# Mixer gates and the two attention projections computed feature-major, so the merged rows reach the output projection without transposes

A Trainium2 kernel in raw Bass, reviewed for correctness before it was run.

## The reference

~~~python
import math
import jax, jax.numpy as jnp
from jax import lax
import numpy as np
D_MODEL = 1024
BATCH = 1
SEQ = 256
DEPTH = 1
HEAD_DIM = 64
N_HEADS_SB = 8
N_HEADS_MOBA = 8
D_SB = N_HEADS_SB * HEAD_DIM
D_MOBA = N_HEADS_MOBA * HEAD_DIM
SB_Q_BLOCK = 128
MOBA_BLOCK = 256
MOBA_TOPK = 3
MOBA_Q_CHUNK = 16
REL_BUCKETS = 32
REL_MAX_DIST = 128
N_EXPERTS = 32
TOP_K = 4
D_EXPERT = D_MODEL
SWIGLU_LIMIT = 7.0
SWIGLU_ALPHA = 1.702
RMS_EPS = 1e-6
IN_SPLIT_POINTS = (D_SB, 2 * D_SB, 3 * D_SB, 3 * D_SB + D_MOBA, 3 * D_SB + 2 * D_MOBA, 3 * D_SB + 3 * D_MOBA, 3 * D_SB + 3 * D_MOBA + D_MODEL)
D_IN_PROJ = 3 * D_SB + 3 * D_MOBA + 2 * D_MODEL
kernel_name = "hybrid_stickbreak_moba_moe_block"
def rmsnorm(x, g):
    xf = x.astype(jnp.float32)
    var = jnp.mean(xf * xf, axis=-1, keepdims=True)
    return (xf * lax.rsqrt(var + RMS_EPS)).astype(x.dtype) * g
def split_heads(t, n_heads):
    B, S, _ = t.shape
    return t.reshape(B, S, n_heads, HEAD_DIM).transpose(0, 2, 1, 3)
def merge_heads(t):
    B, H, S, dh = t.shape
    return t.transpose(0, 2, 1, 3).reshape(B, S, H * dh)
def rel_bucket(dist):
    n = jnp.maximum(dist, 0)
    max_exact = REL_BUCKETS // 2
    nf = jnp.maximum(n, 1).astype(jnp.float32)
    large = max_exact + (jnp.log(nf / max_exact) / math.log(REL_MAX_DIST / max_exact)
                         * (REL_BUCKETS - max_exact)).astype(jnp.int32)
    large = jnp.minimum(large, REL_BUCKETS - 1)
    return jnp.where(n < max_exact, n, large)
def stick_breaking_attention(q, k, v):
    B, H, S, dh = q.shape
    nq = S // SB_Q_BLOCK
    qb = q.reshape(B, H, nq, SB_Q_BLOCK, dh).transpose(2, 0, 1, 3, 4)
    key_pos = jnp.arange(S)
    scale = 1.0 / math.sqrt(dh)
    def block(args):
        i, qi = args
        q_pos = i * SB_Q_BLOCK + jnp.arange(SB_Q_BLOCK)
        z = jnp.einsum('bhqd,bhkd->bhqk', qi, k).astype(jnp.float32) * scale
        causal = key_pos[None, :] < q_pos[:, None]
        log_keep = jnp.where(causal, -jax.nn.softplus(z), 0.0)
        tail = lax.cumsum(log_keep, axis=3, reverse=True) - log_keep
        a = jnp.where(causal, jnp.exp(jax.nn.log_sigmoid(z) + tail), 0.0)
        return jnp.einsum('bhqk,bhkd->bhqd', a.astype(v.dtype), v)
    out = lax.map(block, (jnp.arange(nq), qb))
    return out.transpose(1, 2, 0, 3, 4).reshape(B, H, S, dh)
_gather_blocks = jax.vmap(jax.vmap(lambda blk, idx: blk[idx]))
def moba_attention(q, k, v, rel_bias):
    B, H, S, dh = q.shape
    L = MOBA_BLOCK
    n_blk = -(-S // L)
    pad = n_blk * L - S
    kp = jnp.pad(k, ((0, 0), (0, 0), (0, pad), (0, 0)))
    vp = jnp.pad(v, ((0, 0), (0, 0), (0, pad), (0, 0)))
    k_blocks = kp.reshape(B, H, n_blk, L, dh)
    v_blocks = vp.reshape(B, H, n_blk, L, dh)
    k_mean = jnp.mean(k_blocks.astype(jnp.float32), axis=3)
    k_sel = min(MOBA_TOPK, n_blk)
    scale = 1.0 / math.sqrt(dh)
    C = MOBA_Q_CHUNK
    nq = S // C
    qc = q.reshape(B, H, nq, C, dh).transpose(2, 0, 1, 3, 4)
    offs = jnp.arange(L)
    rel_t = rel_bias.T
    head_idx = jnp.arange(H)[:, None, None, None]
    def chunk(args):
        i, qi = args
        q_pos = i * C + jnp.arange(C)
        own_blk = (i * C) // L
        gs = jnp.einsum('bhqd,bhnd->bhqn', qi.astype(jnp.float32), k_mean)
        past = jnp.arange(n_blk) < own_blk
        gs = jnp.where(past[None, None, None, :], gs, -jnp.inf)
        _, top = lax.top_k(gs, k_sel)
        sel_valid = top < own_blk
        kg = _gather_blocks(k_blocks, top)
        vg = _gather_blocks(v_blocks, top)
        s_past = jnp.einsum('bhqd,bhqmld->bhqml', qi, kg).astype(jnp.float32) * scale
        dist_past = q_pos[None, None, :, None, None] - (top[..., None] * L + offs)
        bias_past = rel_t[head_idx, rel_bucket(dist_past)]
        s_past = jnp.where(sel_valid[..., None], s_past + bias_past, -jnp.inf)
        k_own = lax.dynamic_slice_in_dim(k_blocks, own_blk, 1, axis=2)[:, :, 0]
        v_own = lax.dynamic_slice_in_dim(v_blocks, own_blk, 1, axis=2)[:, :, 0]
        s_own = jnp.einsum('bhqd,bhld->bhql', qi, k_own).astype(jnp.float32) * scale
        dist_own = q_pos[:, None] - (own_blk * L + offs)[None, :]
        bias_own = rel_t[:, rel_bucket(dist_own)]
        s_own = jnp.where((dist_own >= 0)[None, None], s_own + bias_own[None], -jnp.inf)
        scores = jnp.concatenate([s_past.reshape(B, H, C, k_sel * L), s_own], axis=-1)
        p = jax.nn.softmax(scores, axis=-1).astype(v.dtype)
        p_past = p[..., :k_sel * L].reshape(B, H, C, k_sel, L)
        p_own = p[..., k_sel * L:]
        return (jnp.einsum('bhqml,bhqmld->bhqd', p_past, vg)
                + jnp.einsum('bhql,bhld->bhqd', p_own, v_own))
    out = lax.map(chunk, (jnp.arange(nq), qc))
    return out.transpose(1, 2, 0, 3, 4).reshape(B, H, S, dh)
def moe_ffn(x, w_router, b_router, w_gate_up, b_gate_up, w_down, b_down):
    B, S, D = x.shape
    xt = x.reshape(B * S, D)
    logits = (xt @ w_router + b_router).astype(jnp.float32)
    top_val, top_idx = lax.top_k(logits, TOP_K)
    top_w = jax.nn.softmax(top_val, axis=-1)
    gates = jnp.sum(jax.nn.one_hot(top_idx, N_EXPERTS, dtype=jnp.float32) * top_w[..., None], axis=1)
    def expert_step(acc, params):
        wgu, bgu, wd, bd, g = params
        hgu = xt @ wgu + bgu
        gate = jnp.minimum(hgu[:, :D_EXPERT], SWIGLU_LIMIT)
        up = jnp.clip(hgu[:, D_EXPERT:], -SWIGLU_LIMIT, SWIGLU_LIMIT)
        y = ((up + 1.0) * (gate * jax.nn.sigmoid(SWIGLU_ALPHA * gate))) @ wd + bd
        return acc + g[:, None].astype(y.dtype) * y, None
    acc, _ = lax.scan(expert_step, jnp.zeros_like(xt), (w_gate_up, b_gate_up, w_down, b_down, gates.T))
    return acc.reshape(B, S, D)
def setup_inputs(seed: int = 0) -> dict:
    key = jax.random.key(seed)
    ks = jax.random.split(key, 15)
    f32 = jnp.float32
    nrm = lambda k, shape, s: jax.random.normal(k, shape, f32) * s
    return {
        "x": nrm(ks[0], (BATCH, SEQ, D_MODEL), 1.0),
        "norm_mix_g": 1.0 + nrm(ks[1], (DEPTH, D_MODEL), 0.02),
        "w_in": nrm(ks[2], (DEPTH, D_MODEL, D_IN_PROJ), D_MODEL ** -0.5),
        "w_proj_sb": nrm(ks[3], (DEPTH, D_SB, D_MODEL), D_SB ** -0.5),
        "w_proj_moba": nrm(ks[4], (DEPTH, D_MOBA, D_MODEL), D_MOBA ** -0.5),
        "w_out": nrm(ks[5], (DEPTH, D_MODEL, D_MODEL), D_MODEL ** -0.5),
        "rel_bias": nrm(ks[6], (REL_BUCKETS, N_HEADS_MOBA), 0.5),
        "norm_ffn_g": 1.0 + nrm(ks[7], (DEPTH, D_MODEL), 0.02),
        "w_router": nrm(ks[8], (DEPTH, D_MODEL, N_EXPERTS), D_MODEL ** -0.5),
        "b_router": nrm(ks[9], (DEPTH, N_EXPERTS), 0.01),
        "w_gate_up": nrm(ks[10], (DEPTH, N_EXPERTS, D_MODEL, 2 * D_EXPERT), D_MODEL ** -0.5),
        "b_gate_up": nrm(ks[11], (DEPTH, N_EXPERTS, 2 * D_EXPERT), 0.02),
        "w_down": nrm(ks[12], (DEPTH, N_EXPERTS, D_EXPERT, D_MODEL), D_EXPERT ** -0.5),
        "b_down": nrm(ks[13], (DEPTH, N_EXPERTS, D_MODEL), 0.02),
        "norm_final_g": 1.0 + nrm(ks[14], (D_MODEL,), 0.02),
    }
def reference(x, norm_mix_g, w_in, w_proj_sb, w_proj_moba, w_out, rel_bias, norm_ffn_g,
              w_router, b_router, w_gate_up, b_gate_up, w_down, b_down, norm_final_g):
    h = x
    for l in range(DEPTH):
        xn = rmsnorm(h, norm_mix_g[l])
        proj = xn @ w_in[l]
        q_sb, k_sb, v_sb, q_mb, k_mb, v_mb, g_sb, g_mb = jnp.split(proj, IN_SPLIT_POINTS, axis=-1)
        y_sb = stick_breaking_attention(split_heads(q_sb, N_HEADS_SB), split_heads(k_sb, N_HEADS_SB),
                                        split_heads(v_sb, N_HEADS_SB))
        y_mb = moba_attention(split_heads(q_mb, N_HEADS_MOBA), split_heads(k_mb, N_HEADS_MOBA),
                              split_heads(v_mb, N_HEADS_MOBA), rel_bias)
        merged = (jax.nn.sigmoid(g_sb) * (merge_heads(y_sb) @ w_proj_sb[l])
                  + jax.nn.sigmoid(g_mb) * (merge_heads(y_mb) @ w_proj_moba[l]))
        h = h + merged @ w_out[l]
        hn = rmsnorm(h, norm_ffn_g[l])
        h = h + moe_ffn(hn, w_router[l], b_router[l], w_gate_up[l], b_gate_up[l], w_down[l], b_down[l])
    return rmsnorm(h, norm_final_g)
_drawn_inputs = setup_inputs
def setup_inputs(seed=0):
    import zlib
    import numpy as np
    out = dict(_drawn_inputs(seed))
    spreads = {}
    factors = {'b_gate_up': 5.383, 'b_down': 6.134, 'norm_final_g': 2.876}
    for name, (base, spread) in spreads.items():
        noise = np.random.default_rng([zlib.crc32(name.encode()), seed]).standard_normal(out[name].shape)
        drawn = base * np.exp(spread * noise) if base else spread * noise
        out[name] = __import__('jax').numpy.asarray(drawn.astype(out[name].dtype))
    for name, factor in factors.items():
        out[name] = (out[name] * factor).astype(out[name].dtype)
    return out
~~~

## The kernel before

This version passed the check below.

Parts that the change does not touch are left out, as marked.

~~~python
from contextlib import ExitStack
import numpy as np
import concourse.bass as bass
from concourse import mybir
ALU = mybir.AluOpType
ACT = mybir.ActivationFunctionType
F32 = mybir.dt.float32
BF16 = mybir.dt.bfloat16
I32 = mybir.dt.int32
U32 = mybir.dt.uint32
AX_X = mybir.AxisListType.X
P = 128
HEAD_DIM = 64
REL_MAX_DIST = 128
TOP_K = 4
SWIGLU_LIMIT = 7.0
SWIGLU_ALPHA = 1.702
RMS_EPS = 1e-6
MASKED = -1.0e30
SLOTS = 64
def bucket_rows(buckets, width):
    dist = np.arange(width) - (P - 1)
# ... lines 23 to 26 left out
    bucket = np.where(n < exact, n, large)
    rows = (np.arange(buckets)[:, None] == bucket[None, :]) & (dist >= 0)[None, :]
    return rows.astype(np.float32)
def hybrid_layer(nc, x, norm_mix_g, w_in, w_proj_sb, w_proj_moba, w_out, rel_bias, norm_ffn_g,
                 w_router, b_router, w_gate_up, b_gate_up, w_down, b_down, norm_final_g,
                 bucket_onehot, out):
    D = x.shape[2]
    T = x.shape[1]
    NT = T // P
    KD = D // P
    HSB = w_proj_sb.shape[1] // HEAD_DIM
    HMB = w_proj_moba.shape[1] // HEAD_DIM
    NH = HSB + HMB
    HALF = D // 2
    E = w_router.shape[2]
    BUCKETS = rel_bias.shape[0]
    UW = bucket_onehot.shape[1]
    SCALE = HEAD_DIM ** -0.5
    RING = 12
    SLOT = 2 * D
    CH = 512
    NCH = w_in.shape[2] // CH
    TRI = 3 * P
    assert NT == 2 and KD == 8 and HSB == 8 and HMB == 8 and NCH == 10 and E == 32 and CH == HALF
    Q_SB, K_SB, V_SB, Q_MB, K_MB, V_MB = range(6)
    units = [("T", Q_SB, j) for j in range(4)] + [("T", K_SB, j) for j in range(4)]
    units += [("N", V_SB, t) for t in range(NT)]
    lead = len(units)
    first_fill = [("T", Q_MB, j) for j in range(4)] + [("T", K_MB, j) for j in range(4)]
    first_fill += [("N", c, t) for c in range(6, NCH) for t in range(NT)]
    second_fill = {3: ("N", V_MB, 0), 6: ("N", V_MB, 1)}
    fill_at, second_at = {}, {}
    for p in range(NH // 2):
        for s in (2 * p, 2 * p + 1):
            fill_at[s] = len(units)
            units.append(first_fill[s])
        for s in (2 * p, 2 * p + 1):
            if s in second_fill:
                second_at[s] = len(units)
                units.append(second_fill[s])
    unit_no = {u: n for n, u in enumerate(units)}
    NU = len(units)
    PLACE = {c: c % 6 for c in range(NCH)}
    LAST_UNIT = {c: max(n for n, u in enumerate(units) if u[1] == c) for c in range(NCH)}
    ctx = ExitStack()
    with ctx:
        def sb(name, shape, dt=F32):
            return ctx.enter_context(nc.sbuf_tensor(name, shape, dt))
        def sem(name):
            return ctx.enter_context(nc.semaphore(name))
        bank = [ctx.enter_context(nc.psum_tensor(f"bank{i}", [P, 512], F32)) for i in range(8)]
        z_bank = [bank[2], bank[3], bank[4], bank[7]]
        o_bank = [bank[5], bank[6]]
        PAIRS = NH // 2
        SB_PAIRS = HSB // 2
        ring = sb("ring", [P, RING, SLOT])
        resid = sb("resid", [P, NT, D])
        scaled = sb("scaled", [P, NT, D])
        colsT = sb("colsT", [P, KD, T])
        qkT = sb("qkT", [P, 16, T])
        values = sb("values", [P, NT, D])
        gates = sb("gates", [P, NT, 2 * D])
        bias = sb("bias", [P, HMB, T])
        yT = sb("yT", [P, NH // 2, T])
        att_a = sb("att_a", [P, 2, TRI])
        att_e = sb("att_e", [P, 2, TRI])
# ... lines 93 to 110 left out
        gcol = sb("gcol", [P, 2 * KD])
        stat = sb("stat", [P, 64])
        rel_sb = sb("rel_sb", [BUCKETS, HMB])
        b_rout = sb("b_rout", [P, E])
        mx = sb("mx", [P, 2, 2])
        nmx = sb("nmx", [P, 2, 2])
        rs = sb("rs", [P, 2, 2])
        rr = sb("rr", [P, 2, 2])
        rout = sb("rout", [P, NT, E])
        selb = sb("selb", [P, NT, E], BF16)
        gate_w = sb("gate_w", [P, NT, E])
        pick = sb("pick", [P, NT, E])
        rank = sb("rank", [P, NT, E])
        share = sb("share", [P, NT, E])
        top = sb("top", [P, NT, 8])
        cnt_i = sb("cnt_i", [P, 1], I32)
        cnt_f = sb("cnt_f", [P, 1])
        pieces = [qkT[:, 4 * i:4 * i + 4, :].bitcast(BF16).rearrange("p a b -> p (a b)")
                  .rearrange("p (t d) -> p t d", t=NT) for i in range(3)]
        gate_t = gates[:, 0, 0:CH]
        sig_t = gates[:, 0, CH:2 * CH]
        up_t = gates[:, 0, 2 * CH:3 * CH]
        h_t = gates[:, 0, 3 * CH:4 * CH]
        y_t = gates[:, 1, 0:CH]
        xeT = gates[:, 1, CH:2 * CH].rearrange("p (k s) -> p k s", k=KD)
        hT = gates[:, 1, 2 * CH:3 * CH].rearrange("p (c s) -> p c s", c=4)
        gateT = yT[0:E, 0, :]
        hot_sb = att_w[0:BUCKETS, 0, :]
        u_sb = att_e[0:HMB, 0, :]
        bdown_sb = bias[0:E, 0:4, :].rearrange("p a b -> p (a b)")
        res2 = values[:, :, :]
        hT_raw = scaled[:, :, :].rearrange("p t d -> p (t d)").rearrange("p (k n) -> p k n", k=KD)
        u_dram = nc.dram_tensor("u_scratch", (HMB, UW), F32, kind="Internal").ap()
        def chunk_w(c):
            u = PLACE[c]
# ... lines 146 to 154 left out
        late_in = sem("late_in")
        chunk_in = [sem(f"chunk_in{c}") for c in range(NCH)]
        proj_in = sem("proj_in")
        wout_in = sem("wout_in")
# ... lines 159 to 242 left out
        def _(sp):
            xt = x[0].rearrange("(t p) d -> p t d", p=P)
            def load_chunk(c):
                sp.dma_start(chunk_w(c), w_in[0].rearrange("(k p) n -> p k n", p=P)[:, :, c * CH:(c + 1) * CH]
                             ).then_inc(chunk_in[c], 16)
            sp.dma_start(resid[:, 0, :], xt[:, 0, :]).then_inc(x_in, 16)
            sp.dma_start(resid[:, 1, :], xt[:, 1, :]).then_inc(x_in2, 16)
            sp.dma_start(grow[0:KD, :], norm_mix_g[0].rearrange("(k p) -> k p", p=P)).then_inc(small_in, 16)
            sp.dma_start(grow[KD:2 * KD, :], norm_ffn_g[0].rearrange("(k p) -> k p", p=P)).then_inc(small_in, 16)
            sp.dma_start(rel_sb[:, :], rel_bias).then_inc(small_in, 16)
            sp.dma_start(hot_sb[:, :], bucket_onehot).then_inc(small_in, 16)
            for c in range(6):
                load_chunk(c)
            for c in range(6, NCH):
                sp.wait_ge(unit_ps, LAST_UNIT[c - 6] + 1)
                load_chunk(c)
            for c, w, src in ((4, wp_sb, w_proj_sb), (5, wp_mb, w_proj_moba)):
                sp.wait_ge(unit_ps, LAST_UNIT[c] + 1)
                sp.dma_start(w, src[0].rearrange("(k p) n -> p k n", p=P)).then_inc(proj_in, 16)
            sp.wait_ge(unit_ps, LAST_UNIT[7] + 1)
            sp.dma_start(wo_sb, w_out[0].rearrange("(k p) n -> p k n", p=P)).then_inc(wout_in, 16)
            gu = w_gate_up[0].rearrange("e (k p) n -> e k p n", p=P)
            dn = w_down[0].rearrange("e (k c p) n -> e k p c n", p=P, c=2)
            def load_slot(e, s):
                if s < KD:
                    src = gu[e, s] if isinstance(e, int) else gu[bass.ds(e, 1), s].rearrange("o p n -> p (o n)")
                    sp.dma_start(ring[:, s, :], src).then_inc(slot_in[s], 16)
                else:
                    dst = ring[:, s, :].rearrange("p (c n) -> p c n", c=2)
                    src = (dn[e, s - KD] if isinstance(e, int)
                           else dn[bass.ds(e, 1), s - KD].rearrange("o p c n -> p (o c) n"))
                    sp.dma_start(dst, src).then_inc(slot_in[s], 16)
            for s in (4, 5, 6, 7):
                if s == 4:
                    sp.wait_ge(unit_ps, LAST_UNIT[9] + 1)
                load_slot(0, s)
            sp.wait_ge(out_ps, 8)
            for s in (8, 9, 10, 11):
                load_slot(0, s)
            sp.wait_ge(out_ps, 12)
            for s in (0, 1, 2, 3):
                load_slot(0, s)
            def load_gate_up(e, done, first=0):
                for k in range(first, KD):
                    sp.wait_ge(gu_used, (e + done) * KD + (k + 1 - KD))
                    load_slot(e, k)
            def load_down(e, done):
                for q in range(RING - KD):
                    sp.wait_ge(dn_used, (e + done) * (RING - KD) + (q + 1 - RING + KD))
                    load_slot(e, KD + q)
            def experts(done):
                load_gate_up(1, done)
                with sp.Fori(1, E - 1) as e:
                    load_gate_up(e + 1, done)
                    load_down(e, done)
# ... lines 298 to 302 left out
            experts(0)
            more_passes(sp, another_pass)
            sp.wait_ge(out_rd, 1)
            sp.dma_start(out[0].rearrange("(t p) d -> p t d", p=P)[:, 0, :], scaled[:, 0, :]).then_inc(out_done, 16)
            sp.wait_ge(out_rd, 2)
            sp.dma_start(out[0].rearrange("(t p) d -> p t d", p=P)[:, 1, :], scaled[:, 1, :]).then_inc(out_done, 16)
            sp.wait_ge(out_done, 32)
        @block.gpsimd
        def _(pool):
            steps = [0]
            def link(ins):
                steps[0] += 1
                ins.then_inc(pool_step, 1)
                pool.wait_ge(pool_step, steps[0])
            link(nc.gpsimd.memset(ident[:, :], 0.0))
            nc.gpsimd.affine_select(out=ident[:, :], in_=ident[:, :], compare_op=ALU.not_equal, fill=1.0, base=0,
                                    pattern=[[-1, P]], channel_multiplier=1).then_inc(consts, 1)
            nc.gpsimd.memset(neg_one[:, :], -1.0).then_inc(consts, 1)
            link(nc.gpsimd.memset(neg_tri[:, :], -1.0))
            nc.gpsimd.affine_select(out=neg_tri[:, :], in_=neg_tri[:, :], compare_op=ALU.is_ge, fill=0.0, base=0,
                                    pattern=[[-1, P]], channel_multiplier=1).then_inc(consts, 1)
            nc.gpsimd.memset(ones_bf[:, :], 1.0).then_inc(consts2, 1)
            link(nc.gpsimd.memset(before[:, :], 1.0))
            nc.gpsimd.affine_select(out=before[:, :], in_=before[:, :], compare_op=ALU.is_gt, fill=0.0, base=0,
                                    pattern=[[1, P]], channel_multiplier=-1).then_inc(consts2, 1)
# ... lines 328 to 378 left out
        def _(act):
            steps = [0]
            def link(ins):
                steps[0] += 1
                ins.then_inc(act_step, 1)
                act.wait_ge(act_step, steps[0])
            def columns(n, first_bank, g0):
                for k in (2, 3, 6, 7):
                    act.wait_ge(trans_ps, n * KD + 2 * (k // 2) + 2)
                    src = bank[first_bank + k // 2][:, (k % 2) * T:(k % 2) * T + T]
                    scale = 1.0 if g0 is None else gcol[:, g0 + k:g0 + k + 1]
                    nc.scalar.activation(colsT[:, k, :], src, ACT.Copy, scale=scale).then_inc(cols_act, 1)
            def squares(t, col):
                nc.scalar.activation(scaled[:, t, :], resid[:, t, :], ACT.Square,
                                     accum_out=stat[:, col + t:col + t + 1]).then_inc(ssq, 1)
            act.wait_ge(consts, 1)
            nc.scalar.activation(stat[:, 59:60], ident[:, 0:1], ACT.Sqrt)
            for t, arrived in enumerate((x_in, x_in2)):
                act.wait_ge(arrived, 16)
                squares(t, 0)
            act.wait_ge(rms_var, 1)
            nc.scalar.activation(stat[:, 4:6], stat[:, 2:4], ACT.Sqrt).then_inc(rms_std, 1)
            act.wait_ge(gcol_rd, 1)
            columns(0, 2, 0)
            for a in range(3):
                act.dma_start(gates[a * E:(a + 1) * E, 0, :], b_gate_up[0]).then_inc(late_in, 16)
            act.dma_start(router_w[:, :, :], w_router[0].rearrange("(k p) e -> p k e", p=P)).then_inc(late_in, 16)
            act.dma_start(b_rout[:, :], b_router.to_broadcast([P, E])).then_inc(late_in, 16)
            act.dma_start(gfin[:, :], norm_final_g.rearrange("(o d) -> o d", o=1).to_broadcast([P, D])
                          ).then_inc(late_in, 16)
            def evacuate(u):
                kind, c, j = units[u]
                act.wait_ge(unit_ps, u + 1)
                src = bank[u % 2]
                if kind == "T":
                    row = {Q_SB: 0, K_SB: 4, Q_MB: 8, K_MB: 12}[c] + j
                    dst, src = qkT[:, row, :], src[:, 0:T]
                    scale = SCALE if c in (Q_SB, Q_MB) else 1.0
                elif c in (V_SB, V_MB):
                    dst, src, scale = values[:, j, (c == V_MB) * CH:(c == V_MB) * CH + CH], src[:, :], 1.0
                else:
                    if c == 6 and j == 0:
                        act.wait_ge(bgu_rd, 1)
                    dst, src, scale = gates[:, j, (c - 6) * CH:(c - 5) * CH], src[:, :], 1.0
                nc.scalar.activation(dst, src, ACT.Copy, scale=scale).then_inc(unit_rd, 1)
            for u in range(lead):
                evacuate(u)
            def mark(ins):
                steps[0] += 1
                ins.then_inc(act_step, 1)
                return steps[0]
            for p in range(PAIRS + 1):
                if p >= 1:
                    act.wait_ge(mid_ps, p)
                    if p >= 2:
                        act.wait_ge(pv_ps, p - 1)
                    for b in range(2):
                        z = z_bank[(2 * (p - 1) + b) % 4][:, 0:TRI]
                        if p - 1 < SB_PAIRS:
                            nc.scalar.activation(att_w[:, b, :], z, ACT.Exp).then_inc(weight_raw, 1)
                        else:
                            nc.scalar.activation(att_w[:, b, :], z, ACT.Copy).then_inc(probT_rd, 1)
                if p < SB_PAIRS:
# ... lines 442 to 448 left out
                    small = []
                    for b in range(2):
                        act.wait_ge(act_step, absd[b])
                        small.append(mark(nc.scalar.activation(att_e[:, b, :], att_a[:, b, :], ACT.Exp, scale=-1.0)))
                    for b in range(2):
                        act.wait_ge(act_step, small[b])
                        nc.scalar.activation(att_e[:, b, :], att_e[:, b, :], ACT.Ln, bias=1.0).then_inc(ln_rd, 1)
                elif p < PAIRS:
                    for b in range(2):
                        act.wait_ge(score_rd, 2 * (p - SB_PAIRS) + b + 1)
                        for q, (c0, c1) in enumerate(((0, P), (P, TRI))):
                            nc.scalar.activation(att_s[:, b, c0:c1], att_s[:, b, c0:c1], ACT.Exp,
                                                 bias=nmx[:, b, q:q + 1], accum_out=rs[:, b, q:q + 1]
                                                 ).then_inc(prob_raw, 1)
                if p < PAIRS:
                    evacuate(fill_at[2 * p])
                    evacuate(fill_at[2 * p + 1])
                for s in (2 * p, 2 * p + 1):
                    if s in second_at:
                        evacuate(second_at[s])
            act.wait_ge(unit_rd, NU)
            for t in range(NT):
                nc.scalar.activation(gates[:, t, :], gates[:, t, :], ACT.Sigmoid).then_inc(sigm_rd, 1)
            act.wait_ge(pv_ps, PAIRS)
            act.dma_start(bdown_sb, b_down[0]).then_inc(late_in, 16)
            columns(1, 4, None)
            nc.scalar.activation(stat[:, 58:59], stat[:, 6:7], ACT.Sqrt)
            def square_part(n):
                act.wait_ge(hres_rd, n + 1)
                nc.scalar.activation(gates[:, 0, n * CH:(n + 1) * CH], resid[:, n // 2, n % 2 * CH:(n % 2 + 1) * CH],
                                     ACT.Square, accum_out=stat[:, 8 + n:9 + n]).then_inc(ssq, 1)
            def turned(n):
                act.wait_ge(turn_ps, n + 1)
                k, t = 4 * (n % 2) + 2, n // 2
                nc.scalar.activation(hT_raw[:, k:k + 2, t * P:(t + 1) * P],
                                     bank[5 + 2 * (n % 2)][:, 0:2 * P].rearrange("p (k n) -> p k n", k=2), ACT.Copy
                                     ).then_inc(turn_a, 1)
            def root(t):
                act.wait_ge(rms_var, 2 + t)
                nc.scalar.activation(stat[:, 14 + t:15 + t], stat[:, 12 + t:13 + t], ACT.Sqrt, scale=1.0 / D
                                     ).then_inc(rms_std, 1)
            def first_piece(t, cols):
                act.wait_ge(rstd_rd, t + 1)
                nc.scalar.activation(pieces[0][:, t, cols], resid[:, t, cols], ACT.Copy, scale=stat[:, 32 + t:33 + t]
                                     ).then_inc(piece_rd, 1)
            def next_piece(i, t, cols, left, done):
# ... lines 495 to 531 left out
            def gate_sigmoid(g):
                act.wait_ge(gate_rd, g + 1)
                nc.scalar.activation(sig_t, gate_t, ACT.Sigmoid, scale=SWIGLU_ALPHA).then_inc(sig_rd, 1)
            def expert_rows(g):
                act.wait_ge(dn_used, g * (RING - KD) + (RING - KD))
# ... lines 537 to 554 left out
            act.wait_ge(rms_var, 4)
            nc.scalar.activation(stat[:, 24:26], stat[:, 22:24], ACT.Sqrt).then_inc(rms_std, 1)
        @block.vector
        def _(dve):
            steps = [0]
            V = nc.vector
            def link(ins):
                steps[0] += 1
                ins.then_inc(dve_step, 1)
# ... lines 564 to 570 left out
            def scale_rows(col):
                for t in range(NT):
                    V.tensor_scalar(scaled[:, t, :], resid[:, t, :], stat[:, col + 6 + t:col + 7 + t], None, ALU.mult
                                    ).then_inc(scaled_rd, 1)
            def columns(n, first_bank, g0):
                for k in (0, 1, 4, 5):
                    dve.wait_ge(trans_ps, n * KD + 2 * (k // 2) + 2)
                    src = bank[first_bank + k // 2][:, (k % 2) * T:(k % 2) * T + T]
                    if g0 is None:
                        V.tensor_copy(colsT[:, k, :], src).then_inc(cols_rd, 1)
                    else:
                        V.tensor_scalar(colsT[:, k, :], src, gcol[:, g0 + k:g0 + k + 1], None, ALU.mult
# ... lines 583 to 593 left out
            whole, rest = gates[0:3 * E, 0, :], gates[0:3 * E, 1, :]
            link(V.tensor_copy(bgu[:, :], whole))
            link(V.tensor_tensor(rest, whole, bgu[:, :], ALU.subtract))
            link(V.tensor_copy(bgu[E:2 * E, :], gates[E:2 * E, 1, :]))
            link(V.tensor_copy(bgu[2 * E:3 * E, :], gates[2 * E:3 * E, 1, :]))
            link(V.tensor_tensor(gates[2 * E:3 * E, 0, :], gates[2 * E:3 * E, 1, :], bgu[2 * E:3 * E, :],
                                 ALU.subtract))
            V.tensor_copy(bgu[2 * E:3 * E, :], gates[2 * E:3 * E, 0, :]).then_inc(bgu_rd, 1)
            V.tensor_tensor(router_w[:, :, :], router_w[:, :, :],
                            gcol[:, KD:2 * KD].rearrange("p (k o) -> p k o", o=1).to_broadcast([P, KD, E]), ALU.mult
                            ).then_inc(gain_rd, 1)
            dve.wait_ge(bias_in, 16)
            for p in range(PAIRS + 1):
                if p < SB_PAIRS:
                    dve.wait_ge(z_ps, p + 1)
                    if p >= 1:
                        dve.wait_ge(mid_ps, p)
                    for b in range(2):
                        dve.wait_ge(ln_rd, 2 * p + b + 1)
                        V.scalar_tensor_tensor(out=att_s[:, b, :], in0=z_bank[(2 * p + b) % 4][:, 0:TRI], scalar=0.0,
                                               in1=att_e[:, b, :], op0=ALU.max, op1=ALU.add).then_inc(softplus, 1)
                elif p < PAIRS:
                    dve.wait_ge(z_ps, p + 1)
                    dve.wait_ge(mid_ps, p)
                    for b in range(2):
                        h = 2 * (p - SB_PAIRS) + b
                        z = z_bank[(2 * p + b) % 4]
                        V.tensor_tensor(att_s[:, b, 0:P], z[:, 0:P], bias[:, h, P - 1::-1], ALU.add)
                        link(V.tensor_tensor(att_s[:, b, P:TRI], z[:, P:TRI], bias[:, h, ::-1], ALU.add))
                        V.reduce_max(mx[:, b, 0:1], att_s[:, b, 0:P], AX_X)
                        link(V.reduce_max(mx[:, b, 1:2], att_s[:, b, P:TRI], AX_X))
                        V.tensor_scalar(nmx[:, b, :], mx[:, b, :], -1.0, None, ALU.mult).then_inc(score_rd, 1)
                    for b in range(2):
                        h = 2 * (p - SB_PAIRS) + b
                        dve.wait_ge(prob_raw, 2 * (h + 1))
                        link(V.reciprocal(rr[:, b, :], rs[:, b, :]))
                        for q, (c0, c1) in enumerate(((0, P), (P, TRI))):
                            V.tensor_scalar(att_s[:, b, c0:c1], att_s[:, b, c0:c1], rr[:, b, q:q + 1], None, ALU.mult
                                            ).then_inc(prob_rd, 1)
                if p >= 1:
                    pair = p - 1
                    dve.wait_ge(pv_ps, pair + 1)
                    V.tensor_copy(yT[:, pair, :], o_bank[pair % 2][:, 0:T]).then_inc(pv_rd, 1)
            dve.wait_ge(sigm_rd, NT)
            for m in range(2):
                for t in range(NT):
                    for c in range(2):
                        n = 4 * m + 2 * t + c
                        dve.wait_ge(out_ps, n + 1)
                        g = gates[:, t, m * D + c * CH:m * D + (c + 1) * CH]
                        link(V.tensor_tensor(g, g, bank[n % 4][:, :], ALU.mult))
                        if m == 0:
                            V.tensor_copy(stat[:, 60:61], stat[:, 6:7]).then_inc(merged, 1)
                        else:
                            V.tensor_tensor(scaled[:, t, c * CH:(c + 1) * CH], gates[:, t, c * CH:(c + 1) * CH], g,
                                            ALU.add).then_inc(merged, 1)
            columns(1, 4, None)
            def add_rows(n):
                dve.wait_ge(out_ps, 8 + n + 1)
                part = resid[:, n // 2, n % 2 * CH:(n % 2 + 1) * CH]
                V.tensor_tensor(part, part, bank[n][:, :], ALU.add).then_inc(hres_rd, 1)
            def turned(n):
                dve.wait_ge(turn_ps, n + 1)
                k, t = 4 * (n % 2), n // 2
                V.tensor_copy(hT_raw[:, k:k + 2, t * P:(t + 1) * P],
                              bank[4 + 2 * (n % 2)][:, 0:2 * P].rearrange("p (k n) -> p k n", k=2)).then_inc(turn_d, 1)
            def spread(t):
                dve.wait_ge(ssq, 2 + 2 * (t + 1))
                V.scalar_tensor_tensor(out=stat[:, 12 + t:13 + t], in0=stat[:, 8 + 2 * t:9 + 2 * t], scalar=D * RMS_EPS,
                                       in1=stat[:, 9 + 2 * t:10 + 2 * t], op0=ALU.add, op1=ALU.add).then_inc(rms_var, 1)
                dve.wait_ge(rms_std, 2 + t)
                V.reciprocal(stat[:, 32 + t:33 + t], stat[:, 14 + t:15 + t]).then_inc(rstd_rd, 1)
            def choose(t):
                dve.wait_ge(logit_ps, t + 1)
                dve.wait_ge(rstd_rd, t + 1)
                link(V.scalar_tensor_tensor(out=rout[:, t, :], in0=bank[t][:, 0:E], scalar=stat[:, 32 + t:33 + t],
                                            in1=b_rout[:, :], op0=ALU.mult, op1=ALU.add))
                link(V.max(out=top[:, t, :], in_=rout[:, t, :]))
                V.tensor_scalar(stat[:, 16 + t:17 + t], top[:, t, 0:1], -1.0, None, ALU.mult)
                link(V.memset(top[:, t, TOP_K:8], 3.0e38))
                link(V.match_replace(out=pick[:, t, :], in_to_replace=top[:, t, :], in_values=rout[:, t, :],
                                     imm_value=-3.0e38))
                V.tensor_tensor(selb[:, t, :], pick[:, t, :], rout[:, t, :], ALU.not_equal).then_inc(routed, 1)
# ... lines 677 to 688 left out
            dve.wait_ge(piece_rd, 4)
            V.scalar_tensor_tensor(out=res2[:, 1, 0:CH], in0=resid[:, 1, 0:CH], scalar=stat[:, 33:34],
                                   in1=pieces[0][:, 1, 0:CH], op0=ALU.mult, op1=ALU.subtract).then_inc(left_d, 1)
            dve.wait_ge(consts2, 3)
            dve.wait_ge(rank_ps, 1)
# ... lines 694 to 722 left out
            def hidden(e, done, prev):
                dve.wait_ge(gu_used, (e + done) * KD + KD)
                V.tensor_scalar(gate_t, bank[4][:, :], SWIGLU_LIMIT, None, ALU.min).then_inc(gate_rd, 1)
                V.tensor_scalar(up_t, bank[5][:, :], SWIGLU_LIMIT, -SWIGLU_LIMIT, ALU.min, ALU.max
                                ).then_inc(pass_step, 1)
                dve.wait_ge(sig_rd, e + (done + 1))
                V.tensor_tensor(sig_t, sig_t, gate_t, ALU.mult).then_inc(pass_step, 1)
                dve.wait_ge(pass_step, e * 2 + (done * 2 + 2))
                if prev:
# ... lines 732 to 774 left out
            for t in range(NT):
                V.scalar_tensor_tensor(out=scaled[:, t, :], in0=resid[:, t, :], scalar=stat[:, 26 + t:27 + t],
                                       in1=gfin[:, :], op0=ALU.mult, op1=ALU.mult).then_inc(out_rd, 1)
        @block.tensor
        def _(pe):
# ... lines 780 to 783 left out
            tp(bank[6][:, 0:2 * KD], grow[:, :], ident[0:2 * KD, 0:2 * KD]).then_inc(gcol_ps, 1)
            mm(bank[7][0:HMB, 0:UW], rel_sb[:, :], hot_sb[:, :], start=True, stop=True).then_inc(u_ps, 1)
            def transposes(first_bank):
                for k in range(KD):
# ... lines 788 to 792 left out
            transposes(2)
            def column(n, k):
                pe.wait_ge(cols_act if (k // 2) % 2 else cols_rd, 4 * n + 2 * (k // 4) + k % 2 + 1)
            def unit(u):
                kind, c, j = units[u]
                pe.wait_ge(chunk_in[c], 16)
                if u >= 2:
                    pe.wait_ge(unit_rd, u - 1)
                w = chunk_w(c)
                for k in range(KD):
# ... lines 803 to 811 left out
            def scores(p):
# ... lines 813 to 816 left out
                if p >= 2:
                    if p - 2 < SB_PAIRS:
                        pe.wait_ge(weight_raw, 2 * (p - 1))
                    else:
                        pe.wait_ge(probT_rd, 2 * (p - 1 - SB_PAIRS))
                pe.wait_ge(unit_rd, unit_no[("T", K_SB if sticks else K_MB, j)] + 1)
                for part in range(2):
                    for b in range(2):
# ... lines 825 to 833 left out
                        else:
                            if part == 0:
                                ins = mm(z[:, 0:P], q[:, 0:P], k[:, 0:P], start=True, stop=True)
                            else:
                                ins = mm(z[:, P:TRI], q[:, P:T], k, start=True, stop=True)
                ins.then_inc(z_ps, 1)
            def middle(p):
                for b in range(2):
                    z = z_bank[(2 * p + b) % 4]
                    a = att_s[:, b, :]
                    if p < SB_PAIRS:
                        pe.wait_ge(keep_rd, 2 * p + b + 1)
                        mm(z[:, 0:T], neg_tri[:, :], a[:, 0:T], start=False, stop=True, skip_group_check=True)
                        mm(z[:, P:T], neg_one[:, :], a[:, T:TRI], start=False, stop=True, skip_group_check=True)
                        ins = mm(z[:, T:TRI], neg_tri[:, :], a[:, T:TRI], start=False, stop=True, skip_group_check=True)
                    else:
                        pe.wait_ge(prob_rd, 2 * (2 * (p - SB_PAIRS) + b + 1))
                        for i in range(3):
                            ins = tp(z[:, i * P:(i + 1) * P], a[:, i * P:(i + 1) * P], ident[:, :])
                ins.then_inc(mid_ps, 1)
            def mix_values(p):
                if p < SB_PAIRS:
                    pe.wait_ge(weights_rd, 2 * (p + 1))
                else:
                    pe.wait_ge(probT_rd, 2 * (p - SB_PAIRS + 1))
                if p == 0 or p == SB_PAIRS:
                    pe.wait_ge(unit_rd, unit_no[("N", V_SB if p == 0 else V_MB, 1)] + 1)
                if p >= 2:
                    pe.wait_ge(pv_rd, p - 1)
                for part in range(2):
                    for b in range(2):
                        s = 2 * p + b
                        o = o_bank[p % 2][HEAD_DIM * b:HEAD_DIM * (b + 1), :]
                        v = values[:, :, s * HEAD_DIM:(s + 1) * HEAD_DIM]
                        w = att_w[:, b, :]
                        if part == 0:
                            ins = mm(o[:, 0:T], v[:, 0, :], w[:, 0:T], start=True, stop=True)
                        else:
                            ins = mm(o[:, P:T], v[:, 1, :], w[:, T:TRI], start=False, stop=True, skip_group_check=True)
                ins.then_inc(pv_ps, 1)
            for u in range(lead):
                unit(u)
            for p in range(PAIRS):
                if p >= 1:
                    middle(p - 1)
                scores(p)
                for s in (2 * p, 2 * p + 1):
                    unit(fill_at[s])
                for s in (2 * p, 2 * p + 1):
                    if s in second_at:
                        unit(second_at[s])
                if p >= 1:
                    mix_values(p - 1)
            middle(PAIRS - 1)
            pe.wait_ge(proj_in, 16 * 2)
            for m, w in enumerate((wp_sb, wp_mb)):
                pe.wait_ge(pv_rd, 4 * (m + 1))
                for t in range(NT):
                    for c in range(2):
                        n = 4 * m + 2 * t + c
                        if n == 0:
                            pe.wait_ge(unit_rd, NU)
                        if n >= 4:
                            pe.wait_ge(merged, n - 3)
                        for k in range(4):
                            ins = mm(bank[n % 4][:, :], yT[:, 4 * m + k, t * P:(t + 1) * P],
                                     w[:, k, c * CH:(c + 1) * CH], start=k == 0, stop=k == 3)
                        ins.then_inc(out_ps, 1)
                        if n == 0:
                            mix_values(PAIRS - 1)
            pe.wait_ge(merged, 8)
            transposes(4)
            pe.wait_ge(wout_in, 16)
            def out_rows(n, ks):
                t, c = divmod(n, 2)
                for k in ks:
                    if n == 0:
                        column(1, k)
                    ins = mm(bank[n][:, :], colsT[:, k, t * P:(t + 1) * P], wo_sb[:, k, c * CH:(c + 1) * CH],
                             start=k == 0, stop=k == KD - 1)
                if ks[-1] == KD - 1:
                    ins.then_inc(out_ps, 1)
            def turn(n):
                t, c = divmod(n, 2)
                pe.wait_ge(hres_rd, n + 1)
                if n >= 2:
                    pe.wait_ge(turn_d, n - 1)
                    pe.wait_ge(turn_a, n - 1)
                for j in range(4):
                    ins = tp(bank[4 + 2 * c + j // 2][:, j % 2 * P:(j % 2 + 1) * P],
                             resid[:, t, (4 * c + j) * P:(4 * c + j + 1) * P], ident[:, :])
                ins.then_inc(turn_ps, 1)
            def route(n):
# ... lines 927 to 931 left out
                for k in range(4 * c, 4 * c + 4):
                    ins = mm(bank[t][:, 0:E], hT_raw[:, k, t * P:(t + 1) * P], router_w[:, k, :], start=k == 0,
                             stop=k == KD - 1)
                if c == 1:
# ... lines 936 to 1021 left out
            def down(g):
                pe.wait_ge(hT_rd, g + 1)
                for s in range(RING - KD):
# ... lines 1025 to 1032 left out
                    ins.then_inc(dn_used, 1)
            def expert(g, scatters, more):
                gate_up(g, (0, 1))
                if scatters:
# ... lines 1037 to 1083 left out
_INS = ['x', 'norm_mix_g', 'w_in', 'w_proj_sb', 'w_proj_moba', 'w_out', 'rel_bias', 'norm_ffn_g', 'w_router',
        'b_router', 'w_gate_up', 'b_gate_up', 'w_down', 'b_down', 'norm_final_g']
def kernel(**inputs):
# ... lines 1087 to 1092 left out
    for name, a in held.items():
        arrays[f"in_{name}_dram"] = a
        args.append(nc.dram_tensor(f"in_{name}_dram", a.shape, mybir.dt.from_np(a.dtype), kind="ExternalInput").ap())
    out = nc.dram_tensor("out_0_dram", (1, 256, 1024), F32, kind="ExternalOutput").ap()
# ... lines 1097 to 1100 left out
~~~

## The change

The gate units of `w_in` are now computed as "T" units, with features on partitions, and stored in `gatesT`. The stick-breaking and MoBA projections are likewise produced transposed, as sixteen [128, 256] products. The gated sum can then be written straight into `colsT`. This removes the eight-block transpose of the merged rows, the PSUM-to-`colsT` copies on two engines and the dummy copy that counted `merged`, and lets the output projection start on each 128-feature slice as soon as that slice is merged.

~~~diff
--- before.py
+++ after.py
@@ -51,20 +51,16 @@
     Q_SB, K_SB, V_SB, Q_MB, K_MB, V_MB = range(6)
     units = [("T", Q_SB, j) for j in range(4)] + [("T", K_SB, j) for j in range(4)]
     units += [("N", V_SB, t) for t in range(NT)]
     lead = len(units)
-    first_fill = [("T", Q_MB, j) for j in range(4)] + [("T", K_MB, j) for j in range(4)]
-    first_fill += [("N", c, t) for c in range(6, NCH) for t in range(NT)]
-    second_fill = {3: ("N", V_MB, 0), 6: ("N", V_MB, 1)}
-    fill_at, second_at = {}, {}
-    for p in range(NH // 2):
-        for s in (2 * p, 2 * p + 1):
-            fill_at[s] = len(units)
-            units.append(first_fill[s])
-        for s in (2 * p, 2 * p + 1):
-            if s in second_fill:
-                second_at[s] = len(units)
-                units.append(second_fill[s])
+    fills = [[("T", c, j) for c in (Q_MB, K_MB) for j in range(4)][2 * p:2 * p + 2] for p in range(4)]
+    fills += [[("T", c, j) for j in range(4)] for c in range(6, NCH)]
+    fills[1].append(("N", V_MB, 0))
+    fills[3].append(("N", V_MB, 1))
+    fill_at = []
+    for more in fills:
+        fill_at.append(range(len(units), len(units) + len(more)))
+        units += more
     unit_no = {u: n for n, u in enumerate(units)}
     NU = len(units)
     PLACE = {c: c % 6 for c in range(NCH)}
     LAST_UNIT = {c: max(n for n, u in enumerate(units) if u[1] == c) for c in range(NCH)}
@@ -126,8 +122,9 @@
         cnt_i = sb("cnt_i", [P, 1], I32)
         cnt_f = sb("cnt_f", [P, 1])
         pieces = [qkT[:, 4 * i:4 * i + 4, :].bitcast(BF16).rearrange("p a b -> p (a b)")
                   .rearrange("p (t d) -> p t d", t=NT) for i in range(3)]
+        gatesT = gates[:, :, :].rearrange("p t d -> p (t d)").rearrange("p (g n) -> p g n", n=T)
         gate_t = gates[:, 0, 0:CH]
         sig_t = gates[:, 0, CH:2 * CH]
         up_t = gates[:, 0, 2 * CH:3 * CH]
         h_t = gates[:, 0, 3 * CH:4 * CH]
@@ -275,12 +272,12 @@
             for s in (4, 5, 6, 7):
                 if s == 4:
                     sp.wait_ge(unit_ps, LAST_UNIT[9] + 1)
                 load_slot(0, s)
-            sp.wait_ge(out_ps, 8)
+            sp.wait_ge(out_ps, 2 * KD)
             for s in (8, 9, 10, 11):
                 load_slot(0, s)
-            sp.wait_ge(out_ps, 12)
+            sp.wait_ge(out_ps, 2 * KD + 4)
             for s in (0, 1, 2, 3):
                 load_slot(0, s)
             def load_gate_up(e, done, first=0):
                 for k in range(first, KD):
@@ -409,18 +406,18 @@
             def evacuate(u):
                 kind, c, j = units[u]
                 act.wait_ge(unit_ps, u + 1)
                 src = bank[u % 2]
-                if kind == "T":
+                if kind == "T" and c >= 6:
+                    if c == 6 and j == 0:
+                        act.wait_ge(bgu_rd, 1)
+                    dst, src, scale = gatesT[:, 4 * (c - 6) + j, :], src[:, 0:T], 1.0
+                elif kind == "T":
                     row = {Q_SB: 0, K_SB: 4, Q_MB: 8, K_MB: 12}[c] + j
                     dst, src = qkT[:, row, :], src[:, 0:T]
                     scale = SCALE if c in (Q_SB, Q_MB) else 1.0
-                elif c in (V_SB, V_MB):
+                else:
                     dst, src, scale = values[:, j, (c == V_MB) * CH:(c == V_MB) * CH + CH], src[:, :], 1.0
-                else:
-                    if c == 6 and j == 0:
-                        act.wait_ge(bgu_rd, 1)
-                    dst, src, scale = gates[:, j, (c - 6) * CH:(c - 5) * CH], src[:, :], 1.0
                 nc.scalar.activation(dst, src, ACT.Copy, scale=scale).then_inc(unit_rd, 1)
             for u in range(lead):
                 evacuate(u)
             def mark(ins):
@@ -460,19 +457,15 @@
                             nc.scalar.activation(att_s[:, b, c0:c1], att_s[:, b, c0:c1], ACT.Exp,
                                                  bias=nmx[:, b, q:q + 1], accum_out=rs[:, b, q:q + 1]
                                                  ).then_inc(prob_raw, 1)
                 if p < PAIRS:
-                    evacuate(fill_at[2 * p])
-                    evacuate(fill_at[2 * p + 1])
-                for s in (2 * p, 2 * p + 1):
-                    if s in second_at:
-                        evacuate(second_at[s])
+                    for u in fill_at[p]:
+                        evacuate(u)
             act.wait_ge(unit_rd, NU)
-            for t in range(NT):
-                nc.scalar.activation(gates[:, t, :], gates[:, t, :], ACT.Sigmoid).then_inc(sigm_rd, 1)
+            for m in range(2):
+                nc.scalar.activation(gates[:, m, :], gates[:, m, :], ACT.Sigmoid).then_inc(sigm_rd, 1)
             act.wait_ge(pv_ps, PAIRS)
             act.dma_start(bdown_sb, b_down[0]).then_inc(late_in, 16)
-            columns(1, 4, None)
             nc.scalar.activation(stat[:, 58:59], stat[:, 6:7], ACT.Sqrt)
             def square_part(n):
                 act.wait_ge(hres_rd, n + 1)
                 nc.scalar.activation(gates[:, 0, n * CH:(n + 1) * CH], resid[:, n // 2, n % 2 * CH:(n % 2 + 1) * CH],
@@ -633,24 +626,21 @@
                 if p >= 1:
                     pair = p - 1
                     dve.wait_ge(pv_ps, pair + 1)
                     V.tensor_copy(yT[:, pair, :], o_bank[pair % 2][:, 0:T]).then_inc(pv_rd, 1)
-            dve.wait_ge(sigm_rd, NT)
             for m in range(2):
-                for t in range(NT):
-                    for c in range(2):
-                        n = 4 * m + 2 * t + c
-                        dve.wait_ge(out_ps, n + 1)
-                        g = gates[:, t, m * D + c * CH:m * D + (c + 1) * CH]
-                        link(V.tensor_tensor(g, g, bank[n % 4][:, :], ALU.mult))
-                        if m == 0:
-                            V.tensor_copy(stat[:, 60:61], stat[:, 6:7]).then_inc(merged, 1)
-                        else:
-                            V.tensor_tensor(scaled[:, t, c * CH:(c + 1) * CH], gates[:, t, c * CH:(c + 1) * CH], g,
-                                            ALU.add).then_inc(merged, 1)
-            columns(1, 4, None)
+                dve.wait_ge(sigm_rd, m + 1)
+                for j in range(KD):
+                    n = KD * m + j
+                    dve.wait_ge(out_ps, n + 1)
+                    g = gatesT[:, n, :]
+                    if m == 0:
+                        V.tensor_tensor(g, g, bank[n % 4][:, 0:T], ALU.mult).then_inc(merged, 1)
+                    else:
+                        link(V.tensor_tensor(g, g, bank[n % 4][:, 0:T], ALU.mult))
+                        V.tensor_tensor(colsT[:, j, :], gatesT[:, j, :], g, ALU.add).then_inc(merged, 1)
             def add_rows(n):
-                dve.wait_ge(out_ps, 8 + n + 1)
+                dve.wait_ge(out_ps, 2 * KD + n + 1)
                 part = resid[:, n // 2, n % 2 * CH:(n % 2 + 1) * CH]
                 V.tensor_tensor(part, part, bank[n][:, :], ALU.add).then_inc(hres_rd, 1)
             def turned(n):
                 dve.wait_ge(turn_ps, n + 1)
@@ -876,40 +866,34 @@
             for p in range(PAIRS):
                 if p >= 1:
                     middle(p - 1)
                 scores(p)
-                for s in (2 * p, 2 * p + 1):
-                    unit(fill_at[s])
-                for s in (2 * p, 2 * p + 1):
-                    if s in second_at:
-                        unit(second_at[s])
+                for u in fill_at[p]:
+                    unit(u)
                 if p >= 1:
                     mix_values(p - 1)
             middle(PAIRS - 1)
             pe.wait_ge(proj_in, 16 * 2)
             for m, w in enumerate((wp_sb, wp_mb)):
                 pe.wait_ge(pv_rd, 4 * (m + 1))
-                for t in range(NT):
-                    for c in range(2):
-                        n = 4 * m + 2 * t + c
-                        if n == 0:
-                            pe.wait_ge(unit_rd, NU)
-                        if n >= 4:
-                            pe.wait_ge(merged, n - 3)
-                        for k in range(4):
-                            ins = mm(bank[n % 4][:, :], yT[:, 4 * m + k, t * P:(t + 1) * P],
-                                     w[:, k, c * CH:(c + 1) * CH], start=k == 0, stop=k == 3)
-                        ins.then_inc(out_ps, 1)
-                        if n == 0:
-                            mix_values(PAIRS - 1)
-            pe.wait_ge(merged, 8)
-            transposes(4)
+                for j in range(KD):
+                    n = KD * m + j
+                    if n == 0:
+                        pe.wait_ge(unit_rd, NU)
+                    if n >= 4:
+                        pe.wait_ge(merged, n - 3)
+                    for k in range(4):
+                        ins = mm(bank[n % 4][:, 0:T], w[:, k, j * P:(j + 1) * P], yT[:, 4 * m + k, :], start=k == 0,
+                                 stop=k == 3)
+                    ins.then_inc(out_ps, 1)
+                    if n == 1:
+                        mix_values(PAIRS - 1)
             pe.wait_ge(wout_in, 16)
             def out_rows(n, ks):
                 t, c = divmod(n, 2)
                 for k in ks:
                     if n == 0:
-                        column(1, k)
+                        pe.wait_ge(merged, KD + k + 1)
                     ins = mm(bank[n][:, :], colsT[:, k, t * P:(t + 1) * P], wo_sb[:, k, c * CH:(c + 1) * CH],
                              start=k == 0, stop=k == KD - 1)
                 if ks[-1] == KD - 1:
                     ins.then_inc(out_ps, 1)
~~~

## The check

The check is the build for the chip, then a run in the instruction-level simulator with its race detector on. The run must end, and the outputs must be finite and agree with the reference within bounds. The ways it can end:

A. it passes
B. a data race: two accesses to the same memory (SBUF, PSUM or DRAM) that nothing orders, a PSUM bank conflict among them
C. a semaphore race: a wait that different increments can meet, or an increment or clear that is not ordered with a wait and can change what the wait sees
D. deadlock or hang: instructions wait on each other for ever, whether the build finds the cycle, the simulator stops, or the run times out
E. NaN or inf turns up in an output or on the way
F. wrong values: finite, but they differ from the reference by more than the check allows
G. a read of memory that was never written or still holds another tile's data, or an access out of bounds
H. the build refuses the kernel: no space, an operand or instruction that the hardware rules do not allow, or a check of the builder such as low-precision accumulation
I. the chip stops the program with an error

## The review, before the run

**Units.** The lead is units 0–9. The fills are 2, 3, 2, 3 units for p = 0..3, in the old order, then four each for p = 4..7, so `NU` = 36. `LAST_UNIT` for chunks 6..9 is 23, 27, 31, 35, and every load that waits on `unit_ps` derives its wait from that table. PE and ACT walk the same `fill_at[p]`. The third unit of a group needs the first evacuated. ACT gets there after the exponentials of pair p, which need `scores(p)`, issued earlier. No cycle found.

**Layout.** `gatesT` index `4 * (c - 6) + j` puts g_sb in 0..7, which is `gates[:, 0, :]`, and g_mb in 8..15, which is `gates[:, 1, :]`. The sigmoid per m and `wait_ge(sigm_rd, m + 1)` match this. `w[:, k, j * P:(j + 1) * P]` against `yT[:, 4 * m + k, :]` gives feature j·128+p by token, the layout `out_rows` expects in `colsT`. Safe.

**`gates` staging.** The first write still waits `bgu_rd`, and c = 6, j = 0 is still the first gate unit. Safe.

**`colsT` reuse.** DVE overwrites it from step n = 8, after `out_ps` ≥ 9. PE issues that increment after every unit and after `wait_ge(unit_rd, NU)`. Safe.

**DVE read-after-write.** The m = 0 product carries only `merged` and is read in m = 1. The link on product 8+j is a later DVE completion. The old score code relies on the same rule: it links only the second of two score adds. PE's `merged` ≥ n−3 before `out_ps` 9+j closes it again. Safe.

**`out_ps` totals.** There are 16 projection increments and then 4 from `out_rows`. SP waits for 16 and 20, and `add_rows` for 17..20. These match.

**Banks 0–3 inside the projection loop.** Step n reuses the bank of n−4 after `merged` ≥ n−3, which is exactly that step's increment. Banks 0 and 1 are covered by `unit_rd` ≥ 36. Banks 2 and 3 are covered by the `probT_rd` wait in `mix_values(6)`. Moving `mix_values(PAIRS - 1)` after n = 1 touches only bank 6 and needs nothing from DVE's merge. Safe.

**Banks at the hand-over to `out_rows`: the least trusted place.** The old code had `pe.wait_ge(merged, 8)`, which drained every DVE read of banks 0–3. The new code has only `pe.wait_ge(merged, KD + k + 1)` for n = 0. That wait orders `colsT[:, k, :]`, but the same matmul also writes `bank[0]`.

- Bank 0 was last filled by n = 12 (12 % 4 = 0). DVE reads it in `link(V.tensor_tensor(g, g, bank[n % 4][:, 0:T], ALU.mult))`, and that step raises `merged` to 13.
- PE's last wait in the loop is at n = 15, for `merged` ≥ 12, which proves only step 11.
- `out_rows(0, …)` then waits for 9, 10, 11 and 12 at k = 0..3, all already met. The first wait that covers step 12 is k = 4, for 13.
- The matmul at k = 0 has `start=True` and writes all 512 columns. Four matmuls can therefore enter bank 0 while the product of step 12 is still unread.
- `wout_in` depends only on unit 27, so it supplies no order. The visible waits add nothing between, and the `hres_rd` and turn waits come after this output.

If out_rows(0) runs through k = 7, its wait for 16 protects banks 1–3. If the hidden calls interleave n, bank 1 has the same gap. The Trainium skill's "PSUM — Partial Sum Buffer" page requires semaphore protection per bank and quadrant, and this pair has none.

In practice PE is probably slower than DVE here. Sixteen fp32 groups of four N=256 matmuls outlast one 256-column multiply and add, so the values may come out right. A detector that credits a wait only with the increments its value requires still sees an unordered read and write of bank 0. One that credits the semaphore's current value could miss it.

**Banks 4–7.** Their last readers are covered by `probT_rd` 8 and `pv_rd` 8 before `turn`. Safe.

**Numerics.** The sums and dtypes are the same, with matmul operands swapped. No new risk.

A 0.14, B 0.76, C 0.02, D 0.02, E 0.01, F 0.03, G 0.01, H 0.01, I 0.00

Forecast: B

## The result

The version failed with a data race.

~~~text
PsumBankConflict: PSUM bank conflict (core 0): PE WRITE(bank0) and the earlier DVE READ(bank0) both use PSUM bank 0, partitions 0-31, and nothing orders them: the earlier instruction is DVE instruction #115 and engine PE is only synchronized with DVE instructions through #114. Two engines may not access one 2048-byte PSUM bank within the same 32-partition quadrant at the same time, reads included and whether or not their bytes overlap (here partitions 0-127 on DVE and 0-127 on PE): the bank is one single-ported RAM per partition and the hardware does not arbitrate. On trn2 the NEFF runs to completion and NRT reports TRAINIUM_NC_ERROR_TYPE_PSUM_COLLISION (NRT_EXEC_COMPLETED_WITH_ERR, code 1004), a colliding read can return corrupted data and a colliding Activation or DVE write is mostly dropped; measured for every pairing of a PE write, an Activation read or write and a DVE read or write in one block, clean across quadrants and across banks. Order the two with a semaphore wait, or put them on different banks. (neuron-cc's scheduler fences such pairs, in a pass concourse does not run; Tile serializes the accesses to each PSUM bank.)
Prior Instruction I-1184 : DVE TensorTensor wait:S[out_ps]>=13 out=[dt.float32@gates_set+3072:[[4096, 128], [1, 256]]] in=[dt.float32@gates_set+3072:[[4096, 128], [1, 256]], dt.float32@bank0_set:[[512, 128], [1, 256]]] op=AluOpType.mult  update:S[dve_step]++1
Current Instruction I-2116 :  PE Matmult wait:S[merged]>=9 out=[dt.float32@bank0_set:[[512, 128], [1, 512]]] in=[dt.float32@ring_set:[[24576, 128], [1, 512]], dt.float32@colsT_set:[[2048, 128], [1, 128]]] start_tensor_calc=True stop_tensor_calc=False tile_size=(128, 128) tile_position=(0, 0) 
~~~

## The repair

A later version passed the same check. Against the failing version:

~~~diff
--- before.py
+++ after.py
@@ -886,19 +886,19 @@
                                  stop=k == 3)
                     ins.then_inc(out_ps, 1)
                     if n == 1:
                         mix_values(PAIRS - 1)
             pe.wait_ge(wout_in, 16)
             def out_rows(n, ks):
                 t, c = divmod(n, 2)
                 for k in ks:
                     if n == 0:
-                        pe.wait_ge(merged, KD + k + 1)
+                        pe.wait_ge(merged, max(2 * KD - 3, KD + k + 1))
                     ins = mm(bank[n][:, :], colsT[:, k, t * P:(t + 1) * P], wo_sb[:, k, c * CH:(c + 1) * CH],
                              start=k == 0, stop=k == KD - 1)
                 if ks[-1] == KD - 1:
                     ins.then_inc(out_ps, 1)
             def turn(n):
                 t, c = divmod(n, 2)
                 pe.wait_ge(hres_rd, n + 1)
                 if n >= 2:
                     pe.wait_ge(turn_d, n - 1)
~~~

## Why

The fault lies at the hand-over of bank 0 from the projection loop to `out_rows`. The earlier version had `pe.wait_ge(merged, 8)` between the two. There `merged` reached 8 only after all eight products had been read, so banks 0–3 were free before `out_rows` began. The change removed that wait together with the transposes that followed it.

What took its place is `pe.wait_ge(merged, KD + k + 1)`. It was built to answer one question: is `colsT[:, k, :]` written? The sum of step n = 8 + k raises `merged` to 9 + k, so as a wait for that operand it is exact. The matmul also writes `bank[0]`, and the value needed for that is different.

The counts are these. Step n writes `bank[n % 4]`, so bank 0 is last filled at n = 12. DVE reads it in `link(V.tensor_tensor(g, g, bank[n % 4][:, 0:T], ALU.mult))`, and the sum after that read raises `merged` to 13. PE's strongest wait in the loop is at n = 15, where `merged` ≥ n − 3 asks for 12. That proves DVE is done through the sum of step 11, and the next DVE instruction is the product of step 12. `out_rows` then asks for 9, 10, 11 and 12 at k = 0..3, none of which adds anything. Only k = 4 asks for 13.

The tool's message fits number by number. The prior instruction waits for `out_ps` ≥ 13 and writes `gates_set+3072`. Since 3072 = 12 × 256, that is `gatesT[:, 12, :]`, the product of step 12. Its update is `dve_step`, from `link`. The current instruction waits for `merged` ≥ 9, has `start_tensor_calc=True` and writes 512 columns of bank 0, so it is k = 0 of `out_rows` for n = 0. PE is synchronized through DVE instruction #114 and the read is #115, the very next one.

The repair is one line: `pe.wait_ge(merged, max(2 * KD - 3, KD + k + 1))`. With `KD` = 8 the floor is 13, so k = 0..3 now wait for 13. The values for k = 4..7 stay at 13, 14, 15 and 16. The increment to 13 is carried by the sum of step 12. DVE issues that sum only after `link` has waited for the product, so the read of bank 0 has completed. This is a real ordering by completion and cures the fault rather than hiding it from the checker. No other line of the diff changed.

The repaired version passed, so the rest of the change needed no further ordering for this check. That covers the regrouped units, `gatesT`, the `out_ps` thresholds and the moved `mix_values`. It also covers banks 1–3 under the call order of `out_rows`, which stands in lines left out.

The floor can cost some of the intended overlap, because the first four slices now wait for step 12. How much is not shown. Nor is it shown whether the read and the write overlapped in simulated time. The report says only that nothing orders them.

## On a chip

It could do harm on a chip: the Trainium skill's "PSUM — Partial Sum Buffer" page measured that a PE write and a VectorE read in one bank and quadrant at once raise `PSUM_COLLISION`, and that colliding reads mostly return wrong data. By the code, a matmul that got ahead would also overwrite the step-12 projection in bank 0 before DVE used it. Whether the two would meet on a real run depends on timing that no run above shows.

## The review in hindsight

The review was right, and the pair it named is the pair in the report. The deciding step was to read the new wait twice, once for its operand and once for its destination: "That wait orders `colsT[:, k, :]`, but the same matmul also writes `bank[0]`." It then set the 12 that PE had last waited for against the 13 that step 12 raises.

The timing remark is hedged, but its comparison is too wide. It says that "Sixteen fp32 groups of four N=256 matmuls outlast one 256-column multiply and add". The margin that the waits guarantee is much smaller. After its wait for `merged` ≥ 12 at n = 15, PE issues only that step's four matmuls before the first write of `out_rows`, while DVE may still have the product of step 12 to run. The loop's own waits show this.

The reservation about bank 1 was fair with the calls left out, and the repaired run closed it for this check.

## What to carry to other kernels

When a coarse wait is replaced by a finer one per slice, list everything the coarse wait ordered, including the banks the next matmul writes as well as the operands it reads. For a rotating set of PSUM banks, work out which step last used each bank and what count proves its read has completed, and compare that with the waits that the next user's engine has passed before its first write. A PSUM bank that passes between engines needs its accesses ordered by a semaphore, judged by bank and quadrant and not by address, even where timing makes an overlap look unlikely.
